# A change to a kernel

A Trainium2 kernel in raw Bass. Each change is traced through the code before it is run; then its result is given, and at the end why.

## The inputs

From the reference program:

~~~python
D_MODEL = 1024
BATCH = 1
SEQ = 1024
DEPTH = 1
SSM_HEADDIM = 64
SSM_HEADS = 16
SSM_INNER = SSM_HEADS * SSM_HEADDIM
SSM_GROUPS = 2
SSM_HPG = SSM_HEADS // SSM_GROUPS
SSM_STATE = 64
CONV_K = 4
CHUNK = 128
CONV_DIM = SSM_INNER + 2 * SSM_GROUPS * SSM_STATE
ATT_HEADS = 8
ATT_HEADDIM = 128
ATT_INNER = ATT_HEADS * ATT_HEADDIM
Q_BLOCK = 128
N_BRANCHES = 2
EPS = 1e-6
IN_SPLITS = (SSM_INNER, CONV_DIM, SSM_HEADS, ATT_INNER, ATT_INNER, ATT_INNER, ATT_INNER, ATT_HEADS, N_BRANCHES * D_MODEL)
IN_COLS = int(sum(IN_SPLITS))
CHUNK_2 = 64
D_MIX = D_MODEL
HEAD_DIM = 64
ATT_WIDTH = 3 * D_MIX // 8
ATT_HEADS_2 = ATT_WIDTH // HEAD_DIM
ATT_PAST_CHUNKS = 8
ATT_BAND = (ATT_PAST_CHUNKS + 1) * CHUNK_2
REL_CLIP = 128
ML_WIDTH = 3 * D_MIX // 8
ML_HEADS = ML_WIDTH // HEAD_DIM
CONV_WIDTH = 4
GLA_WIDTH = D_MIX - ATT_WIDTH - ML_WIDTH
GLA_HEADS = 4
GLA_DV = GLA_WIDTH // GLA_HEADS
GLA_DK = GLA_DV // 2
GLA_KW = GLA_HEADS * GLA_DK
GLA_RANK = 16
GLA_TAU = 16.0
def setup_inputs(seed=0):
    out = dict(first_inputs(seed))
    for name, value in second_inputs(seed + 1).items():
        if name != "x":
            out[name + "_2"] = value
    return out
def setup_inputs(seed=0):
    import zlib
    import numpy as np
    out = dict(_drawn_inputs(seed))
    spreads = {}
    factors = {'b_ada': 6.868,
     'norm_w': 3.819,
     'conv_b': 8.0,
     'd_skip': 129.427,
     'ssm_norm_w': 5.922,
     'b_gate': 21.34,
     'b_alpha_2': 4.986,
     'rel_bias_2': 8.0,
     'ml_norm_g_2': 3.247}
    for name, (base, spread) in spreads.items():
        noise = np.random.default_rng([zlib.crc32(name.encode()), seed]).standard_normal(out[name].shape)
        drawn = base * np.exp(spread * noise) if base else spread * noise
        out[name] = __import__('jax').numpy.asarray(drawn.astype(out[name].dtype))
    for name, factor in factors.items():
        out[name] = (out[name] * factor).astype(out[name].dtype)
    return out
~~~

## The kernel

This version passes the check below. Parts that the changes do not touch are left out, as marked.

~~~python
from contextlib import ExitStack
import concourse.bass as bass
from concourse import mybir
F32 = mybir.dt.float32
F32R = mybir.dt.float32r
ALU = mybir.AluOpType
ACT = mybir.ActivationFunctionType
AX = mybir.AxisListType
P = 128
T = 1024
D = 1024
KT = D // P
# ... lines 13 to 30 left out
PAIRS = 3
HD = 64
W2 = PAIRS * P
# ... lines 34 to 59 left out
NVEC2 = _count(VEC2, [("norm_g_2", 8), ("conv_w_2", CONV_K * 2 * PAIRS), ("b_alpha_2", 1), ("final_g_2", 8),
                      ("ml_norm_g_2", PAIRS), ("gla_norm_g_2", 2)])
# ... lines 62 to 70 left out
N_MG = N_SMALL2 + 1
N_GG = N_MG + PAIRS
N_BAND = N_GG + 2
N_ML = N_BAND + 4 * PAIRS
N_GLA = N_ML + 4 * PAIRS
N_OUT2 = N_GLA + 4
N_TILES = N_OUT2 + 10
def build(nc, io, out):
    ctx = ExitStack()
    with ctx:
# ... lines 81 to 110 left out
        ha_hi = ha("ha_hi", [P, KT, T], F32R)
        ha_lo = ha("ha_lo", [P, KT, T], F32R)
# ... lines 113 to 183 left out
        def split_hi(act, n, adv=0):
            act.wait_ge(w_loaded[n % 2], 16 * (n // 2 + 1) + 16 * adv)
            if n >= 2:
                act.wait_ge(mm_done, n - 1 + 2 * adv)
            act.activation(w_hi[:, n % 2, :, :], w_raw[:, n % 2, :, :], ACT.Copy).then_inc(hi_done, 1)
        def split_lo(dve, n, adv=0):
            dve.wait_ge(hi_done, n + 1 + 2 * adv)
            dve.tensor_tensor(w_lo[:, n % 2, :, :], w_raw[:, n % 2, :, :],
                              w_hi[:, n % 2, :, :].bitcast(F32), ALU.subtract).then_inc(lo_done, 1)
        def project(pe, n, x_hi, x_lo, adv=0, after=None):
            pe.wait_ge(lo_done, n + 1 + 2 * adv)
            if n >= 2:
                pe.wait_ge(acc_free[n % 2], n // 2 + adv)
            for k in range(KT):
                if after is not None:
                    pe.wait_ge(x_lo_done, after + k + 1)
                passes = [(w_hi, x_hi), (w_hi, x_lo), (w_lo, x_hi)]
                for i, (w, x) in enumerate(passes):
                    for h in range(2):
                        mm = pe.matmul(acc[:, n % 2, h * HALF:(h + 1) * HALF], w[:, n % 2, k, :],
                                       x[:, k, h * HALF:(h + 1) * HALF],
                                       start=(k == 0 and i == 0), stop=(k == KT - 1 and i == 2))
            mm.then_inc(mm_done, 1)
        def project_part(pe, n, part, m, adv=0):
# ... lines 208 to 212 left out
            for k in range(kpart * KT // 2, (kpart + 1) * KT // 2):
                passes = [(w_hi, ha_hi), (w_hi, ha_lo), (w_lo, ha_hi)]
# ... lines 215 to 232 left out
        class Norm:
# ... lines 234 to 236 left out
            def __init__(self, use):
                self.use = use
                self.tiles = use * KT
            def act(self, act, x, sq, root, beside=lambda f: None):
                for f in range(KT):
                    beside(f)
                    if f >= 2:
                        act.wait_ge(self.summed, self.tiles + f - 1)
                    act.activation(sq[:, f % 2, :], x[:, f, :], ACT.Square).then_inc(self.squared, 1)
                self.act_root(act, root)
# ... lines 247 to 257 left out
            def dve(self, dve, root, rstd):
                dve.wait_ge(self.rooted, self.use + 1)
                dve.reciprocal(rstd[:, :], root[:, :])
        class Softplus:
            ready = sem("softplus_u_ready")
            exped = sem("softplus_exped")
            def __init__(self, use):
                self.use = use
            def act(self, act, u, e, relu):
                act.wait_ge(self.ready, self.use + 1)
                act.activation(e, u, ACT.Abs)
                act.activation(relu, u, ACT.Relu)
                act.drain()
                act.activation(e, e, ACT.Exp, scale=-1.0).then_inc(self.exped, 1)
            def dve_ratio(self, dve, e, s, s2):
                dve.wait_ge(self.exped, self.use + 1)
                dve.tensor_scalar(s, e, 2.0, None, ALU.add)
                dve.drain()
                dve.reciprocal(s2, s)
                dve.drain()
                dve.tensor_tensor(s, e, s2, ALU.mult)
                dve.drain()
                dve.tensor_tensor(s2, s, s, ALU.mult)
                dve.drain()
            def dve_series(self, dve, relu, s, s2, p):
                dve.tensor_scalar(p, s2, 1.0 / 15, None, ALU.mult)
                for c in (13, 11, 9, 7, 5, 3):
                    dve.drain()
                    dve.scalar_tensor_tensor(p, p, 1.0 / c, s2, ALU.add, ALU.mult)
                dve.drain()
                dve.scalar_tensor_tensor(p, p, 1.0, s, ALU.add, ALU.mult)
                dve.drain()
                dve.scalar_tensor_tensor(p, p, 2.0, relu, ALU.mult, ALU.add)
# ... lines 291 to 376 left out
        def act_0(act):
# ... lines 378 to 414 left out
            split_hi(act, N_SMALL1)
# ... lines 416 to 418 left out
            for f in range(KT):
                s, b = a1[:, f:f + 1], ada[:, f:f + 1]
                act.activation(ha_hi[:, f, :], xn[:, f, :], ACT.Identity, scale=s, bias=b).then_inc(x_hi_done, 1)
# ... lines 422 to 426 left out
            split_hi(act, N_XBC)
            end_stage(act, 0)
        def pe_0(pe):
# ... lines 430 to 475 left out
            project(pe, N_SMALL1, ha_hi, ha_lo, after=LO_SPLITS[0])
# ... lines 477 to 487 left out
        def dve_0(dve):
# ... lines 489 to 521 left out
            split_lo(dve, N_SMALL1)
# ... lines 523 to 529 left out
            for f in range(KT):
# ... lines 531 to 536 left out
                dve.tensor_tensor(ha_lo[:, f, :], h_tile[:, f % 2, :], ha_hi[:, f, :].bitcast(F32),
                                  ALU.subtract).then_inc(x_lo_done, 1)
                dve.drain()
            split_lo(dve, N_XBC)
# ... lines 541 to 570 left out
        sp1 = {k: ya(f"sp1_{k}", [P, NT * SPR]) for k in ("e", "relu", "s", "s2", "p")}
        sp1_u = Region(ya.at, at_ya + big)("sp1_u", [64, T])
        softplus1 = Softplus(0)
# ... lines 574 to 581 left out
        def act_1(act):
# ... lines 583 to 585 left out
            for t in range(XBC_TILES):
                n, b = N_XBC + t, t % 2
                split_hi(act, n + 1)
# ... lines 589 to 593 left out
                if t == U_TILE:
# ... lines 595 to 597 left out
                    act.activation(sp1["relu"][:, :], u, ACT.Relu)
# ... lines 599 to 604 left out
        def pe_1(pe):
            begin_stage(pe, 1)
            for t in range(XBC_TILES):
                project(pe, N_XBC + t, ha_hi, ha_lo)
                if t == U_TILE:
                    pe.wait_ge(softplus1.ready, 1)
# ... lines 611 to 632 left out
        def dve_1(dve):
# ... lines 634 to 640 left out
            dve.drain().then_inc(softplus1.ready, 1)
            def conv(t):
                n, b = N_XBC + t, t % 2
                split_lo(dve, n + 1)
# ... lines 645 to 662 left out
            for t in range(XBC_TILES):
                conv(t)
                if t == U_TILE:
                    softplus1.dve_ratio(dve, *(sp1[k][:, :] for k in ("e", "s", "s2")))
                if t == U_TILE + 1:
                    softplus1.dve_series(dve, *(sp1[k][:, :] for k in ("relu", "s", "s2", "p")))
# ... lines 669 to 805 left out
        def act_2(act):
# ... lines 807 to 825 left out
            split_hi(act, N_Z + 1)
            exp_decay(0)
            read_tile(0, 0)
            for c in range(NCHUNK):
                act.wait_ge(x_turned, c + 1)
                act.activation(b_tok[:, :], work[:, 2, 0:P], ACT.Copy).then_inc(b_ready, 1)
                split_hi(act, N_Z + 2 * c + 2)
                read_tile(c, 1)
                split_hi(act, N_Z + 2 * c + 3)
# ... lines 835 to 839 left out
        def dve_2(dve):
# ... lines 841 to 894 left out
            split_lo(dve, N_Z + 1)
            for c in range(NCHUNK):
                weights(c)
                split_lo(dve, N_Z + 2 * c + 2)
                outputs(c)
                if c + 1 < NCHUNK:
                    segments(c + 1)
                    split_lo(dve, N_Z + 2 * c + 3)
                finish(c)
            split_lo(dve, N_GATT + 1)
# ... lines 905 to 933 left out
        def pe_3(pe):
            for b in range(2):
                project(pe, N_GATT + b, ha_hi, ha_lo)
            begin_stage(pe, 3)
            for b in range(2, 4):
                project(pe, N_GATT + b, ha_hi, ha_lo)
            project(pe, N_MIX1, ya_hi, ya_lo, after=LO_SPLITS[3])
            end_stage(pe, 3)
        def act_3(act):
            begin_stage(act, 3)
            act.drain().then_inc(ga_saved, 16)
            for j in range(2):
# ... lines 946 to 961 left out
                if j:
                    split_hi(act, N_GATT + 3)
# ... lines 964 to 969 left out
                split_hi(act, N_GATT + 2 + 2 * j)
# ... lines 971 to 976 left out
            split_hi(act, N_MIX1 + 1)
            end_stage(act, 3)
        def dve_3(dve):
            begin_stage(dve, 3)
            dve.drain().then_inc(yz_done, 2)
            for f in range(KT):
                b = f % 2
                if f and b == 0:
                    split_lo(dve, N_GATT + f // 2 + 1)
# ... lines 986 to 999 left out
            split_lo(dve, N_MIX1 + 1)
# ... lines 1001 to 1014 left out
        def pe_4(pe):
# ... lines 1016 to 1021 left out
            with pe.Fori(0, 3) as j:
                for b in range(2):
                    project(pe, N_MIX1 + 1 + b, ya_hi, ya_lo, adv=j)
            project(pe, N_FOX - 1, ya_hi, ya_lo)
            end_stage(pe, 4)
        def act_4(act):
# ... lines 1028 to 1033 left out
            with act.Fori(0, 3) as j:
                for b in range(2):
                    sigmoid(j, b)
                    split_hi(act, N_MIX1 + b + 2, adv=j)
            sigmoid(3, 0)
            split_hi(act, N_FOX)
            sigmoid(3, 1)
            end_stage(act, 4)
        def dve_4(dve):
# ... lines 1043 to 1056 left out
            with dve.Fori(0, 3) as j:
                for b in range(2):
                    mix(j, b)
                    split_lo(dve, N_MIX1 + b + 2, adv=j)
            mix(3, 0)
            split_lo(dve, N_FOX)
# ... lines 1063 to 1143 left out
        def pe_5(pe):
            for i in range(4):
                project(pe, N_FOX + i, ha_hi, ha_lo)
# ... lines 1147 to 1197 left out
        def act_5(act):
            begin_stage(act, 5)
            for i in range(4):
                n = N_FOX + i
                split_hi(act, n + 1)
# ... lines 1203 to 1205 left out
            def head(h, last=False):
# ... lines 1207 to 1222 left out
                for t in range(NT):
                    if t + 1 < NT:
                        exps(t + 1)
                    if t % 2 == 0:
                        split_hi(act, N_FOX + 5 + t // 2, adv=2 * h)
# ... lines 1228 to 1241 left out
        def dve_5(dve):
            begin_stage(dve, 5)
            dve.drain().then_inc(y_gated, 2)
            for i in range(4):
                split_lo(dve, N_FOX + i + 1)
            def head(h):
# ... lines 1248 to 1271 left out
                for t in range(NT):
# ... lines 1273 to 1277 left out
                    if t % 2 == 0:
                        split_lo(dve, N_FOX + 5 + t // 2, adv=2 * h)
# ... lines 1280 to 1299 left out
        def pe_6(pe):
            project(pe, N_MIX2, ya_hi, ya_lo, after=LO_SPLITS[5])
            begin_stage(pe, 6)
            with pe.Fori(0, 3) as j:
                for b in range(2):
                    project(pe, N_MIX2 + 1 + b, ya_hi, ya_lo, adv=j)
            project(pe, N_OUT1 - 1, ya_hi, ya_lo)
            end_stage(pe, 6)
        def act_6(act):
            begin_stage(act, 6)
            with act.Fori(0, 4) as j:
                for b in range(2):
                    split_hi(act, N_MIX2 + b + 1, adv=j)
# ... lines 1313 to 1317 left out
                    act.activation(row(ha_hi, 2 * j + b), row(merged, 2 * j + b), ACT.Copy).then_inc(x_hi_done, 1)
            end_stage(act, 6)
        def dve_6(dve):
            begin_stage(dve, 6)
            dve.drain().then_inc(gate6_used, 2)
            with dve.Fori(0, 4) as j:
                for b in range(2):
                    n = N_MIX2 + b
                    split_lo(dve, n + 1, adv=j)
# ... lines 1327 to 1334 left out
                    dve.tensor_tensor(row(ha_lo, 2 * j + b), row(merged, 2 * j + b), row(ha_hi, 2 * j + b).bitcast(F32),
# ... lines 1336 to 1369 left out
        def project_side(pe, n, h, k, first=True):
# ... lines 1371 to 1373 left out
            passes = [(w_hi, ha_hi), (w_hi, ha_lo), (w_lo, ha_hi)]
# ... lines 1375 to 1381 left out
        def sp_8(sp):
# ... lines 1383 to 1386 left out
            load_w(sp, N_MG, cols(w_in2f, MG))
            sp.wait_ge(res_done, 2 * KT + 2)
            sp.dma_start(res_scr, res[:, :, :]).then_inc(res_saved, 16)
        def pe_7(pe):
# ... lines 1391 to 1405 left out
            for n in (N_SMALL2, N_MG):
# ... lines 1407 to 1413 left out
            for k in range(KT + LAG):
# ... lines 1415 to 1419 left out
                if k >= LAG:
                    mm = project_side(pe, N_MG, 1, k - LAG, first=False)
# ... lines 1422 to 1424 left out
        def act_7(act):
# ... lines 1426 to 1439 left out
            def h2_hi(h, k):
                act.wait_ge(h2_done, KT * h + k + 1)
                act.activation(ha_hi[:, k, side(h)], h2_tile[:, k % 2, 0:HALF], ACT.Copy).then_inc(x_hi_done, 1)
            for i, (h, f) in enumerate(OUT1):
                if N_OUT1 + i + 1 == N_SMALL2:
                    act.wait_ge(w_part, 3 * 16)
                split_hi(act, N_OUT1 + i + 1)
# ... lines 1447 to 1452 left out
            split_hi(act, N_MG)
# ... lines 1454 to 1456 left out
            split_hi(act, N_MG + 1)
            end_stage(act, 7)
            end_stage(act, 8)
        def dve_7(dve):
            begin_stage(dve, 7)
            dve.drain().then_inc(res_done, 2)
            dve.memset(sums7[:, :, :], 0.0)
            dve.tensor_tensor(w_norm2[:, :], vec1[:, VEC1["final_norm_w"][0]:VEC1["final_norm_w"][1]],
                              vec2[:, VEC2["norm_g_2"][0]:VEC2["norm_g_2"][1]], ALU.mult)
            dve.drain().then_inc(squares_added, 1)
            def total(h):
                dve.drain()
                dve.scalar_tensor_tensor(sums7[:, 1, side(h)], sums7[:, 0, side(h)], EPS, sums7[:, 1, side(h)], ALU.mult, ALU.add)
                dve.drain().then_inc(dve_steps, 1)
            def invert(h):
                dve.wait_ge(norm7.rooted, norm7.use + 2 * h + 1)
                dve.reciprocal(rstd89[:, side(h)], root89[:, side(h)])
                dve.drain()
            def h2(h, k):
                dve.scalar_tensor_tensor(h2_tile[:, k % 2, 0:HALF], res[:, k, side(h)], w_norm2[:, k:k + 1], rstd89[:, side(h)],
                                         ALU.mult, ALU.mult).then_inc(h2_done, 1)
            def h2_lo(h, k):
                dve.wait_ge(x_hi_done, SPLITS[8] + KT * h + k + 1)
                dve.tensor_tensor(ha_lo[:, k, side(h)], h2_tile[:, k % 2, 0:HALF], ha_hi[:, k, side(h)].bitcast(F32),
                                  ALU.subtract).then_inc(x_lo_done, 1)
                dve.drain()
            for i, (h, f) in enumerate(OUT1):
                n = N_OUT1 + i
                split_lo(dve, n + 1)
                if h and f == 2:
                    invert(0)
                if h and f in EARLY_H2:
                    for k in EARLY_H2.get(f - 1, []):
                        h2_lo(0, k)
                    for k in EARLY_H2[f]:
                        h2(0, k)
                projected(dve, n)
                dve.wait_ge(xt_loaded[i % 2], 16 * (i // 2) + 16)
                dve.scalar_tensor_tensor(res[:, f, side(h)], acc[:, n % 2, side(h)], ada[:, 16:24][:, f:f + 1],
                                         xt_tile[:, i % 2, 0:HALF], ALU.mult, ALU.add).then_inc(acc_free[n % 2], 1)
                dve.drain().then_inc(res_done, 1)
                if i == 2 * KT - 1:
                    h2_lo(0, KT - 1)
                dve.wait_ge(norm7.squared, norm7.tiles + i + 1)
                dve.tensor_tensor(sums7[:, :, side(h)], sums7[:, :, side(h)], sq7[:, :, 0:HALF], ALU.add).then_inc(squares_added, 1)
                if f == KT - 1:
                    total(h)
            split_lo(dve, N_MG)
            invert(1)
            h2(1, 0)
            for k in range(KT):
                if k + 1 < KT:
                    h2(1, k + 1)
                h2_lo(1, k)
            split_lo(dve, N_MG + 1)
            end_stage(dve, 7)
            end_stage(dve, 8)
        def pool_7(pool):
            begin_stage(pool, 7)
            for i, (h, f) in enumerate(OUT1):
                pool.wait_ge(res_done, i + 1)
                pool.dma_start(xt_tile[:, i % 2, 0:HALF], xt_scr[:, f, side(h)]).then_inc(xt_loaded[i % 2], 16)
            end_stage(pool, 7)
            end_stage(pool, 8)
        b_gla = Region(at_arena, arena_end)("b_gla", [P, NCHUNK, 1 + CHUNK])
        keep = Region(at_arena + (NCHUNK * (1 + CHUNK) * 4 + 31) // 32 * 32, arena_end)
        B_tok = keep("B_tok", [P, NT, 8])
        em_tok = keep("em_tok", [P, NT, 8])
        PAD = 3
        nxt = keep("nxt", [P, 4, T + 8])
        nxt_t = nxt[:, :, PAD:PAD + T]
        at_arena2 = keep.at
        y2 = Region(at_ya + big, at_ya + 2 * big)("y2", [P, KT, T])
        ar = Region(at_arena2, arena_end)
        spa = {k: ar(f"spa_{k}", [P, T]) for k in ("u", "e", "relu", "s", "s2", "p")}
        bias_rows = ar("bias_rows", [P, 3 * P])
        bias_tile = ar("bias_tile", [P, BANDW])
        bias_moved = sem("bias_moved")
        rel_rev = io["rel_bias_2"].rearrange("a h r -> (a h) r")
        ar = Region(at_ya, at_ya + big)
        spm = {k: ar(f"spm_{k}", [32, T]) for k in ("u", "lf", "m", "s")}
        spm_tok = {k: ar(f"spm_tok_{k}", [P, NT * 32]) for k in ("e", "relu", "s", "s2")}
        ga_t = Region(ar.at, at_ya + big)("ga_t", [P, T])
# ... lines 1540 to 1550 stand in the diff
            for j in range(2):
                load_w(sp, N_GG + j, cols(w_in2f, GG + P * j))
# ... lines 1553 to 1577 stand in the diff
            split_hi(act, N_BAND)
            act.wait_ge(gates_dve, M_READY)
            act.activation(em9[:, :], m9[:, :], ACT.Exp, scale=-1.0).then_inc(gates_act, 1)
            projected(act, N_GG + 1)
            act.activation(y2[:, 7, :], acc[:, (N_GG + 1) % 2, :], ACT.Silu).then_inc(acc_free[(N_GG + 1) % 2], 1)
            act.wait_ge(gates_pe, GATES_TURNED)
            for dst, bank in ((B_tok, 2), (em_tok, 3)):
                act.activation(dst[:, :, :], work[:, bank, 0:NT * 32].rearrange("p (t h) -> p t h", h=32)[:, :, 0:8], ACT.Copy)
            for i in range(4):
                n = N_BAND + i
                split_hi(act, n + 1)
                projected(act, n)
                act.activation(nxt_t[:, i, :], acc[:, n % 2, :], ACT.Copy).then_inc(acc_free[n % 2], 1)
            act.drain().then_inc(nxt_ready, 4)
# ... lines 1592 to 1604 stand in the diff
            project(pe, N_MG + 2, ha_hi, ha_lo)
            pe.wait_ge(gates_dve, P_READY)
            for i in range(NT):
                mm = pe.transpose(work[0:32, 2 + i // 4, i % 4 * P:(i % 4 + 1) * P], spm_tok["e"][:, i * 32:(i + 1) * 32],
                                  ident[:, :])
            mm.then_inc(gates_pe, 1)
            project(pe, N_GG, ha_hi, ha_lo)
            project(pe, N_GG + 1, ha_hi, ha_lo)
            pe.wait_ge(gates_dve, AB_READY)
            pe.wait_ge(gates_act, EM_READY)
            for src, bank in ((spm["u"], 2), (em9, 3)):
                for i in range(NT):
                    mm = pe.transpose(work[:, bank, i * 32:(i + 1) * 32], src[:, i * P:(i + 1) * P], ident[0:32, 0:32])
            mm.then_inc(gates_pe, 1)
            for i in range(4):
                project(pe, N_BAND + i, ha_hi, ha_lo)
            end_stage(pe, 9)
        def dve_9(dve):
            begin_stage(dve, 9)
# ... lines 1624 to 1640 stand in the diff
            dve.tensor_scalar(lf[:, :], work[0:32, 2:4, :].rearrange("p a b -> p (a b)"), -1.0, None, ALU.mult)
            dve.drain()
            dve.tensor_tensor_scan(f9[:, :], lf[:, :], zero_col[0:32, :].to_broadcast([32, T]), 0.0, ALU.add, ALU.add)
            dve.tensor_tensor_scan(m9[:, :], lf[:, :], ig9[:, :], 0.0, ALU.add, ALU.max).then_inc(gates_dve, 1)
            dve.drain()
# ... lines 1646 to 1653 stand in the diff
            dve.drain()
# ... lines 1655 to 1661 stand in the diff
                    dve.drain().then_inc(gates_dve, 1)
            end_stage(dve, 9)
        def pool_9(pool):
            begin_stage(pool, 9)
            pool.memset(b_gla[:, :, 0:1], 0.0)
            pool.memset(nxt[:, :, 0:PAD], 0.0)
            with pool.Fori(0, ML_HEADS) as h:
                pool.dma_start(bias_rows[:, P - 1:3 * P - 1],
                               rel_rev[bass.ds(h, 1), 0:2 * P].rearrange("a r -> (a r)").partition_broadcast(P)
                               ).then_inc(bias_moved, 16)
                wait_here(pool, bias_moved, 64 * h + 16)
                pool.tensor_copy(bias_rows[:, 0:P - 1], bias_rows[:, P - 1:P].to_broadcast([P, P - 1]))
                pool.tensor_copy(bias_rows[:, 3 * P - 1:3 * P], bias_rows[:, P - 1:P])
                pool.tensor_copy(bias_tile[:, 0:3 * P], bias_rows[:, P - 1:P].to_broadcast([P, 3 * P]))
                pool.drain()
                pool.dma_start(skew_scr.rearrange("(q w) -> q w", w=3 * P), bias_rows[:, :]).then_inc(bias_moved, 16)
                wait_here(pool, bias_moved, 64 * h + 32)
                pool.dma_start(bias_tile[:, 3 * P:BANDW],
                               skew_scr[P - 1:P - 1 + P * (3 * P - 1)].rearrange("(q w) -> q w", w=3 * P - 1)[:, 0:2 * P]
                               ).then_inc(bias_moved, 16)
                wait_here(pool, bias_moved, 64 * h + 48)
                pool.memset(bias_tile[0:HD, BANDW - HD:BANDW], MASKED)
                pool.memset(bias_tile[HD:P, 0:HD], MASKED)
                pool.drain()
                pool.dma_start(bias_scr[bass.ds(h, 1), :, :].rearrange("a q w -> q (a w)"), bias_tile[:, :]
                               ).then_inc(bias_moved, 16)
                wait_here(pool, bias_moved, 64 * h + 64)
            pool.wait_ge(gates_dve, RSTD8_READY)
            pool.dma_start(root8_scr, root8[:, :]).then_inc(sums_saved, 16)
            pool.wait_ge(gates_dve, AB_READY)
            pool.dma_start(ml_a_scr, spm["s"][0:8, :]).then_inc(sums_saved, 16)
            pool.wait_ge(sums_saved, 64)
            end_stage(pool, 9)
        ar = Region(at_arena2, arena_end)
        bq = ar("bq", [P, T])
        bk = ar("bk", [P, T])
        bv_tok = ar("bv_tok", [P, NT, P])
        band_max = ar("band_max", [P, 2 * NT])
        band_sum = ar("band_sum", [P, 2 * NT])
        band_inv = ar("band_inv", [P, 2 * NT])
        ar = Region(at_ya, at_ya + big)
        band_bias = ar("band_bias", [P, 2, BANDW])
        band_p = ar("band_p", [P, 4, BANDW])
        band_pt = ar("band_pt", [P, 2, BAND_TILES, P])
        att_tok = ar("att_tok", [P, 2 * NT, HD])
        BU = 2 * NT
        FILLS = FILLS2 + 4 * FOX_HEADS
        bias_loaded, band_gated = sem("bias_loaded"), sem("band_gated")
        V5, U5 = FOX_HEADS, FOX_HEADS * NT
        C5 = FOX_HEADS * FC
        N5 = 4 * (FOX_HEADS + 1)
        tok_done, feat_turned = sem("tok_done"), sem("feat_turned")
        HD_SCALE = float(HD) ** -0.5
        def band_tiles(u):
            return min(u // 2, BAND_TILES - 1) + 1
        def band_chunks(u):
            first = sum(1 if band_tiles(v) <= 4 else 2 for v in range(u))
            n = band_tiles(u)
            return [(first, 0, n)] if n <= 4 else [(first, 0, 3), (first + 1, 3, n)]
        def pair_chunks(m):
            first = band_chunks(2 * m)[0][0]
            spans = [(a, b) for _, a, b in band_chunks(2 * m)]
            return [[(first + 2 * i + r, 2 * m + r, a, b) for r in range(2)] for i, (a, b) in enumerate(spans)]
        BC = band_chunks(BU)[0][0]
        def sp_10(sp):
            for i, off in enumerate((AQ, AK, AV, AG)):
                load_w(sp, N_BAND + i, cols(w_in2f, off))
            with sp.Fori(0, PAIRS - 1) as p:
                for i, off in enumerate((AQ, AK, AV, AG)):
                    load_w(sp, N_BAND + 4 + i, cols(w_in2f, off + P + P * p), adv=2 * p)
        def pool_10(pool):
            begin_stage(pool, 10)
            with pool.Fori(0, PAIRS) as p:
                wait_here(pool, band_gated, p + 1)
                pool.dma_start(band_bias[:, :, :], bias_scr[bass.ds(2 * p, 2), :, :].rearrange("h q w -> q h w")
                               ).then_inc(bias_loaded, 16)
            end_stage(pool, 10)
        def pe_10(pe):
            begin_stage(pe, 10)
            with pe.Fori(0, PAIRS) as p:
                def fill(q):
                    project_part(pe, N_BAND + 4 + q // 4, q % 4, FILLS + 4 * p + q // 4, adv=2 * p)
# ... lines 1744 to 1795 left out
        def act_10(act):
            begin_stage(act, 10)
            with act.Fori(0, PAIRS) as p:
# ... lines 1799 to 1803 left out
                def read_next(h):
                    i, half = divmod(h, 2)
                    read_half(act, N_BAND + 4 + i, half, FILLS + 4 * p + i, nxt_t[:, i, :], adv=2 * p)
# ... lines 1807 to 1811 left out
                for u in range(BU):
                    if u % 4 == 1:
                        split_hi(act, N_BAND + 5 + u // 4, adv=2 * p)
# ... lines 1815 to 1823 left out
        def dve_10(dve):
            begin_stage(dve, 10)
            dve.drain().then_inc(band_gated, 1)
            with dve.Fori(0, PAIRS) as p:
# ... lines 1828 to 1832 left out
                for m in range(NT):
# ... lines 1834 to 1846 left out
                    if m % 2 == 1:
                        split_lo(dve, N_BAND + 5 + m // 2, adv=2 * p)
# ... lines 1849 to 1885 left out
        V10, U10, C10, FILLS10 = V5 + PAIRS, U5 + PAIRS * BU, C5 + PAIRS * BC, FILLS + PAIRS * 4
# ... lines 1887 to 1907 left out
        def sp_11(sp):
            for i, off in enumerate((MQ, MK, MV, MO)):
                load_w(sp, N_ML + i, cols(w_in2f, off))
            with sp.Fori(0, PAIRS - 1) as p:
                for i, off in enumerate((MQ, MK, MV, MO)):
                    load_w(sp, N_ML + 4 + i, cols(w_in2f, off + P + P * p), adv=2 * p)
        def pool_11(pool):
# ... lines 1915 to 1917 left out
            with pool.Fori(0, PAIRS) as p:
# ... lines 1919 to 1930 left out
        def pe_11(pe):
            begin_stage(pe, 11)
            with pe.Fori(0, PAIRS) as p:
# ... lines 1934 to 1951 left out
                pe.wait_ge(nxt_ready, N5 + 4 * (PAIRS + 1) + 4 * p)
# ... lines 1953 to 1977 left out
                pe.wait_ge(tok_done, PAIRS + p + 1)
# ... lines 1979 to 1982 left out
        def act_11(act):
            begin_stage(act, 11)
            with act.Fori(0, PAIRS) as p:
# ... lines 1986 to 1994 left out
                split_hi(act, N_ML + 5, adv=2 * p)
# ... lines 1996 to 2006 left out
                split_hi(act, N_ML + 6, adv=2 * p)
# ... lines 2008 to 2011 left out
                split_hi(act, N_ML + 7, adv=2 * p)
# ... lines 2013 to 2017 left out
                split_hi(act, N_ML + 8, adv=2 * p)
# ... lines 2019 to 2023 left out
            for a in range(2):
                act.drain().then_inc(acc_free[a], 4 * PAIRS)
            end_stage(act, 11)
        def dve_11(dve):
            begin_stage(dve, 11)
            dve.drain().then_inc(ml_gated, 1)
            with dve.Fori(0, PAIRS) as p:
                dve.wait_ge(nxt_ready, N5 + 4 * (PAIRS + 1) + 4 * p)
                for i in range(2):
                    conv_taps(dve, ml_conv[:, i, :], lambda k: nxt[:, i, k:k + T],
                              lambda k: vec2[:, VEC2["conv_w_2"][0] + 2 * PAIRS * k + PAIRS * i:][:, bass.ds(p, 1)]
                              ).then_inc(ml_conved, 1)
                    if i == 0:
                        split_lo(dve, N_ML + 5, adv=2 * p)
                for jb in range(NT):
# ... lines 2039 to 2045 left out
                    if jb in (0, 1, 4):
                        split_lo(dve, N_ML + 6 + (0, 1, 4).index(jb), adv=2 * p)
# ... lines 2048 to 2070 left out
                dve.wait_ge(feat_turned, PAIRS + p + 1)
# ... lines 2072 to 2112 left out
        V11 = V10 + PAIRS
        b_now = b_gla[:, :, 1:1 + CHUNK]
        b_ref = b_gla[:, :, 0:CHUNK].rearrange("p c (s t) -> p c s t", t=SUB)[:, :, :, 0:1]
        NXT_READY = N5 + 4 * (2 * PAIRS + 1)
        FILLS11 = FILLS10 + 4 * PAIRS
# ... lines 2118 to 2170 left out
        def pe_12(pe):
# ... lines 2172 to 2237 left out
            for i in range(2):
                pe.wait_ge(tok_done, 2 * PAIRS + 1 + i)
# ... lines 2240 to 2244 left out
        def act_12(act):
# ... lines 2246 to 2288 left out
            act.wait_ge(ss_ready, PAIRS + 1)
            act.activation(root12[:, :], ss12[:, :], ACT.Sqrt, bias=eps_col[:, :], scale=1.0 / GLA_DV).then_inc(root_ready, 1)
            split_hi(act, N_TAIL)
# ... lines 2292 to 2294 left out
            split_hi(act, N_TAIL + 1)
            end_stage(act, 12)
        y2_ready = sem("y2_ready")
        def dve_12(dve):
# ... lines 2299 to 2392 left out
            dve.wait_ge(root_ready, PAIRS + 1)
# ... lines 2394 to 2400 left out
            def gate(i):
                dve.wait_ge(feat_turned, 2 * PAIRS + 1 + i)
# ... lines 2403 to 2409 left out
            split_lo(dve, N_TAIL)
# ... lines 2411 to 2414 left out
            split_lo(dve, N_TAIL + 1)
# ... lines 2416 to 2424 left out
        TURNED12, ROOTED12, HALVES12, PARTS12 = 2 * PAIRS + 2, PAIRS + 1, FILLS11 + KT, 2 * KT
# ... lines 2426 to 2590 left out
~~~

## The check

Each version is built for the chip and then run in the instruction-level simulator with its race detector on. The run must end, and the outputs must be finite and agree with the reference within bounds. A version can fail by a data race, a semaphore race, a deadlock, NaN or inf, wrong values, a read of memory that it has not written, or a refusal by the build. The simulator fills memory that was never written with NaN and refuses most reads of bytes that still belong to an earlier tile. The race detector takes semaphore waits and drains, with what follows from them, as order. Queue order serves between TensorE's matmuls and transposes, except in the row-tile case below; on another engine it does not order a compute instruction's write after an earlier compute instruction's read, whatever the distance. It also counts as data races, when nothing orders them, two engines on one PSUM bank and 32-partition quadrant, reads included; two matmuls from different row tiles of one tiling mode into one bank and quadrant; and two Pool instructions in which different Q7 cores both read or both write the same 16 partitions, the cores being counted from each operand's start partition. A wait on an engine's compute instruction covers its earlier compute instructions. Most reads of SBUF or PSUM bytes last written under another tensor's name are refused, padding included.

## Change 1, to the kernel above

~~~diff
--- before.py
+++ after.py
@@ -1540,11 +1540,11 @@
         ig9 = ar("ig9", [32, T])
         f9 = ar("f9", [32, T])
         m9, em9 = spm["m"], spm["lf"]
-        softplus_al, softplus_ml = Softplus(1), Softplus(2)
+        softplus_ml, softplus_al = Softplus(1), Softplus(2)
         gates_act, gates_pe, gates_dve = sem("gates_act"), sem("gates_pe"), sem("gates_dve")
         GATES_READ, EM_READY = 1, 2
         ALPHA_MUL, U_TURNED, P_TURNED, GATES_TURNED = 1, 2, 3, 4
-        U_READY, P_READY, M_READY, AB_READY, RSTD8_READY = 1, 2, 3, 4, 5
+        P_READY, M_READY, AB_READY, RSTD8_READY = 1, 2, 3, 4
         def sp_9(sp):
             for j in range(1, PAIRS):
                 load_w(sp, N_MG + j, cols(w_in2f, MG + P * j))
@@ -1553,25 +1553,24 @@
         def act_9(act):
             begin_stage(act, 9)
             def silu_gate(n, i):
-                if n > N_MG + 1:
-                    split_hi(act, n + 1)
                 projected(act, n)
                 act.activation(y2[:, i, :], acc[:, n % 2, :], ACT.Silu).then_inc(acc_free[n % 2], 1)
             act.wait_ge(res_saved, 16)
             act.activation(ig9[:, :], acc[0:32, N_SMALL2 % 2, :], ACT.Identity, bias=gate_bias2[0:32, :])
             act.activation(ga_t[64:64 + GLA_RANK, :], acc[64:64 + GLA_RANK, N_SMALL2 % 2, :], ACT.Copy)
             act.drain().then_inc(gates_act, 1)
-            softplus_al.act(act, spa["u"][:, :], spa["e"][:, :], spa["relu"][:, :])
             silu_gate(N_MG, 3)
             split_hi(act, N_MG + 2)
+            split_hi(act, N_GG)
             act.wait_ge(gates_pe, U_TURNED)
             u = work[:, 2, 0:NT * 32]
             act.activation(spm_tok["e"][:, :], u, ACT.Abs)
             act.activation(spm_tok["relu"][:, :], u, ACT.Relu)
             act.drain()
             act.activation(spm_tok["e"][:, :], spm_tok["e"][:, :], ACT.Exp, scale=-1.0).then_inc(softplus_ml.exped, 1)
-            for j in range(1, PAIRS):
-                silu_gate(N_MG + j, 3 + j)
+            silu_gate(N_MG + 1, 4)
+            softplus_al.act(act, spa["u"][:, :], spa["e"][:, :], spa["relu"][:, :])
+            silu_gate(N_MG + 2, 5)
             split_hi(act, N_GG + 1)
             projected(act, N_GG)
             act.activation(y2[:, 6, :], acc[:, N_GG % 2, :], ACT.Silu).then_inc(acc_free[N_GG % 2], 1)
@@ -1592,13 +1591,13 @@
             end_stage(act, 9)
         def pe_9(pe):
             begin_stage(pe, 9)
+            project(pe, N_MG + 1, ha_hi, ha_lo)
             pe.wait_ge(gates_act, GATES_READ)
             for h in range(2):
                 mm = pe.matmul(work[:, h, :], w_alpha[64:64 + GLA_RANK, :],
                                ga_t[64:64 + GLA_RANK, h * HALF:(h + 1) * HALF], start=True, stop=True)
             mm.then_inc(gates_pe, 1)
-            project(pe, N_MG + 1, ha_hi, ha_lo)
-            pe.wait_ge(gates_dve, U_READY)
+            pe.wait_ge(softplus_ml.ready, softplus_ml.use + 1)
             for i in range(NT):
                 mm = pe.transpose(work[:, 2, i * 32:(i + 1) * 32], spm["u"][:, i * P:(i + 1) * P], ident[0:32, 0:32])
             mm.then_inc(gates_pe, 1)
@@ -1624,17 +1623,17 @@
             dve.wait_ge(gates_act, GATES_READ)
             dve.tensor_scalar(spm["u"][:, :], acc[32:64, N_SMALL2 % 2, :], gate_bias2[32:64, :], -1.0, ALU.add,
                               ALU.mult).then_inc(acc_free[N_SMALL2 % 2], 1)
-            dve.drain().then_inc(gates_dve, 1)
+            dve.drain().then_inc(softplus_ml.ready, 1)
+            split_lo(dve, N_MG + 2)
             dve.wait_ge(gates_pe, ALPHA_MUL)
             dve.tensor_scalar(spa["u"][:, :], work[:, 0:2, :].rearrange("p a b -> p (a b)"),
                               vec2[:, VEC2["b_alpha_2"][0]:VEC2["b_alpha_2"][1]], -1.0, ALU.add, ALU.mult)
             dve.drain().then_inc(softplus_al.ready, 1)
-            split_lo(dve, N_MG + 2)
-            softplus_al.dve_ratio(dve, *(spa[k][:, :] for k in ("e", "s", "s2")))
             split_lo(dve, N_GG)
             softplus_ml.dve_ratio(dve, *(spm_tok[k][:, :] for k in ("e", "s", "s2")))
             softplus_ml.dve_series(dve, *(spm_tok[k][:, :] for k in ("relu", "s", "s2", "e")))
             dve.drain().then_inc(gates_dve, 1)
+            softplus_al.dve_ratio(dve, *(spa[k][:, :] for k in ("e", "s", "s2")))
             split_lo(dve, N_GG + 1)
             dve.wait_ge(gates_pe, P_TURNED)
             lf = spm["lf"]
@@ -1646,8 +1645,9 @@
             dve.tensor_tensor(spm["u"][:, :], ig9[:, :], f9[:, :], ALU.subtract)
             dve.tensor_tensor(spm["s"][:, :], f9[:, :], m9[:, :], ALU.subtract)
             dve.drain().then_inc(gates_dve, 1)
+            split_lo(dve, N_BAND)
             softplus_al.dve_series(dve, *(spa[k][:, :] for k in ("relu", "s", "s2", "p")))
-            split_lo(dve, N_BAND)
+            split_lo(dve, N_BAND + 1)
             dve.drain()
             la = spa["u"]
             dve.tensor_scalar(la[:, :], spa["p"][:, :], -1.0 / GLA_TAU, None, ALU.mult)
@@ -1655,7 +1655,7 @@
             for c in range(NCHUNK):
                 dve.tensor_tensor_scan(b_gla[:, c, 1:1 + CHUNK], la[:, c * CHUNK:(c + 1) * CHUNK],
                                        zero_col[:, :].to_broadcast([P, CHUNK]), 0.0, ALU.add, ALU.add)
-            for i in range(4):
+            for i in range(1, 4):
                 split_lo(dve, N_BAND + i + 1)
                 if i == 1:
                     dve.reciprocal(root8[:, :], root8[:, :])
~~~

### Trace

**Step 1. Inventory of the diff.**
- Setup: `softplus_ml` takes use 1 and `softplus_al` use 2. `U_READY` goes; `P_READY, M_READY, AB_READY, RSTD8_READY` become 1 to 4 on `gates_dve`.
- `act_9`: the split inside `silu_gate` goes. `split_hi(act, N_GG)` stands before the U_TURNED wait. `softplus_al.act` moves between `silu_gate(N_MG + 1, 4)` and `silu_gate(N_MG + 2, 5)`. Touched: w_hi, spa, `y2[:, 4]`, `y2[:, 5]`, `hi_done`, `exped`.
- `pe_9`: `project(pe, N_MG + 1, ...)` moves ahead of the GATES_READ wait; the U transposes wait on `softplus_ml.ready`. Touched: acc, work banks 0 to 2.
- `dve_9`, first part: the drain after `spm["u"]` increments `softplus_ml.ready`; `split_lo(N_MG + 2)` moves before the ALPHA_MUL wait; al's `dve_ratio` moves after the P_READY drain.
- `dve_9`, second part: `split_lo(N_BAND)` goes before al's series, `split_lo(N_BAND + 1)` after it.
- `dve_9`, last loop: `range(1, 4)`.

**Step 2. Do the shared softplus counts match the new uses?** `ready` and `exped` are class attributes, shared by all uses. After stage 1, `ready` is 1 from the drain in `dve_1`, and use 0 accounts for one `exped`. In `dve_9` the drain after `spm["u"]` makes `ready` 2, and the drain after `spa["u"]` makes it 3. PE waits for `softplus_ml.use + 1` = 2; `softplus_al.act` waits for 3. On ACT, the ml Exp gives `exped` 2 and the al Exp gives 3. DVE's ml ratio waits for 2, its al ratio for 3. All `ready` increments come from DVE and all `exped` increments from ACT, each in one order, so no wait can be met by the wrong one.

**Step 3. `gates_dve`.** The U_READY increment is gone. The drain after the ml series gives 1 = P_READY. The scan into `m9` gives 2 = M_READY. The drain after `spm["u"]` and `spm["s"]` gives 3 = AB_READY. The drain at `i == 1` gives 4 = RSTD8_READY. `range(1, 4)` still includes 1. Pool waits for 4, then 3; both are reached. Printed waits use the names.

**Step 4. Weight split sequence.** Let N_MG = m, so N_GG = m+3 and N_BAND = m+5. Stage 7 splits m and m+1 on both engines. ACT now splits m+2, m+3, m+4, m+5, then m+6 to m+9 in the band loop. DVE splits m+2, m+3, m+4, m+5, m+6, then i = 1, 2, 3 give m+7, m+8, m+9. None is skipped or repeated, so `hi_done` and `lo_done` still equal n+1 after tile n.

**Step 5. Can the early `split_hi(N_GG)` overwrite weights in use?** Its slot is that of m+1. It waits `mm_done >= n - 1` = m+2, which is `project(m+1)` complete. That project itself waited `lo_done >= m+2`, so DVE's read of the same `w_hi` slot is also over. DVE's write of `w_lo` for m+3 follows `hi_done >= m+4`, hence the same point. For the load, the raw slot's previous splits ended in stage 7; the guard in `load_w` is not printed, but its call order is unchanged.

**Step 6. Does the moved project lose the protection of GATES_READ?** Tile m+1 uses the acc slot of N_SMALL2 = m-1. ACT reads partitions 0:32 and 64:80 of it, then does `act.drain().then_inc(gates_act, 1)`. DVE waits GATES_READ, reads 32:64 and on that read increments `acc_free[N_SMALL2 % 2]`. `project` waits `acc_free[n % 2] >= n // 2`. Tiles of that parity up to m-1 number exactly (m+1)//2, with DVE's release the last one. ACT's reads therefore precede the matmul through DVE. The x operands were already consumed by N_MG's second-half passes in `pe_7`. This closes both race and collision.

**Step 7. Alpha matmul and transposes.** PE still waits GATES_READ before reading `ga_t`. Alpha, in rows 64:80, writes work banks 0 and 1; the project writes acc; the U transposes, in rows 0:32, write bank 2. No bank is shared across row tiles among them. The transposes' source `spm["u"]` is drained before `ready` 2. P transposes rewrite banks 2 and 3 after P_READY, which DVE gives after `exped` 2. The ml Exp stands after an ACT drain that follows both reads of bank 2, so that overwrite is ordered too.

**Step 8. Is there a cycle at the front?** ACT: GATES_READ, silu of m, hi m+2, then hi m+3 needs project m+1. PE: project m+1 needs only DVE's acc release, which needs GATES_READ. DVE: release, `ready` 2, lo m+2 (ACT supplies it), ALPHA_MUL (PE, after project m+1), `ready` 3, lo m+3. PE then turns U, ACT leaves U_TURNED and issues the ml Exp. DVE does ml ratio and series, P_READY. ACT does silu of m+1, then al.act with `ready` 3 already given before lo m+3. DVE's al ratio gets `exped` 3. Every arrow points backward to something reachable.

**Step 9. And at the back?** DVE's lo m+4 needs hi m+4, which needs project m+2; that has lo m+2 and the acc slot freed by silu of m. PE passes P_READY, then project m+3, with lo m+3 and acc from silu of m+1. ACT then splits m+5 before its M_READY wait, so DVE's earlier `split_lo(N_BAND)` cannot block on M_READY, which DVE gave earlier anyway. `split_lo(N_BAND + 1)` needs hi m+6, behind GATES_TURNED, which needs AB_READY and EM_READY. DVE gives AB_READY before that split. Project m+4 has lo m+4 and acc from the `y2[:, 6, :]` activation. No cycle.

**Step 10. Buffers of the delayed alpha softplus.** `spa["u"]` is written and drained before `ready` 3. ACT reads it, and DVE overwrites it as `la` only after its al ratio waited for `exped` 3, which covers Abs and Relu. `s` and `s2` are drained at the end of the ratio; the splits and ml work touch other names. The series ends in `spa["p"]`; `split_lo(N_BAND + 1)` and then `dve.drain()` precede its read. `spm["u"]` is overwritten after U_TURNED, ACT, `exped` 2, so PE's read is over. The `y2` indices 4 and 5 match the old `3 + j`.

**Step 11. Legality.** No new operand form or allocation appears; the moved instructions keep their engines and shapes.

**Step 12. Weighing.** No fault follows from any printed line. The riskiest change is PE writing N_SMALL2's acc slot without its own GATES_READ wait; `.then_inc(acc_free[N_SMALL2 % 2], 1)` after DVE's GATES_READ wait closes it. What remains open is only the left-out use of these semaphores. The version is expected to pass.

Verdict before the run: it passes the check (chance of passing: 93 in 100).

### Result

The version passed the check. It also gave the right result on a Trainium2 chip.

## Why change 1 passed

A near version deadlocked:

~~~text
DeadlockException: Deadlock detected!
simulate(): machine quiescent with 8 timeline(s) still parked — deadlock:
  The program has branches, so an instruction said to be still to come may never run.
  Core 0: ACT is stuck at I-1877 (Activation, kernel.py:268): softplus_u_ready (Sem116) is 2 and must be >= 3. Everything found on this core that adds to it has run; DVE I-9816 (Drain, just before kernel.py:191) is the last in program order.
[cut]
~~~

From that version to this one:

~~~diff
--- before.py
+++ after.py
@@ -1545,5 +1545,5 @@
         GATES_READ, EM_READY = 1, 2
         ALPHA_MUL, U_TURNED, P_TURNED, GATES_TURNED = 1, 2, 3, 4
-        U_READY, P_READY, M_READY, AB_READY, RSTD8_READY = 1, 2, 3, 4, 5
+        P_READY, M_READY, AB_READY, RSTD8_READY = 1, 2, 3, 4
         def sp_9(sp):
             for j in range(1, PAIRS):
@@ -1598,5 +1598,5 @@
                                ga_t[64:64 + GLA_RANK, h * HALF:(h + 1) * HALF], start=True, stop=True)
             mm.then_inc(gates_pe, 1)
-            pe.wait_ge(gates_dve, U_READY)
+            pe.wait_ge(softplus_ml.ready, softplus_ml.use + 1)
             for i in range(NT):
                 mm = pe.transpose(work[:, 2, i * 32:(i + 1) * 32], spm["u"][:, i * P:(i + 1) * P], ident[0:32, 0:32])
@@ -1624,5 +1624,5 @@
             dve.tensor_scalar(spm["u"][:, :], acc[32:64, N_SMALL2 % 2, :], gate_bias2[32:64, :], -1.0, ALU.add,
                               ALU.mult).then_inc(acc_free[N_SMALL2 % 2], 1)
-            dve.drain().then_inc(gates_dve, 1)
+            dve.drain().then_inc(softplus_ml.ready, 1)
             split_lo(dve, N_MG + 2)
             dve.wait_ge(gates_pe, ALPHA_MUL)
~~~

The weakest place is the shared `ready` semaphore. `Softplus` holds it as a class attribute, and `softplus_al` is now use 2, so its `act.wait_ge(self.ready, self.use + 1)` asks for 3. Stage 1 leaves 1. The drain after `spm["u"]`, now `dve.drain().then_inc(softplus_ml.ready, 1)`, makes 2, and the drain after `spa["u"]` makes 3. PE's `pe.wait_ge(softplus_ml.ready, softplus_ml.use + 1)` asks for 2. DVE makes both stage 9 increments in that order, so each wait gets its own value.

In the near version that first drain still incremented `gates_dve`. With the uses already swapped, the alpha drain brought the count only to 2. The message shows this: ACT stuck with softplus_u_ready at 2 and needing 3, and everything found that adds to it already run. The `U_READY` removal belongs with this: with no increment for it, `gates_dve` must number P_READY to RSTD8_READY as 1 to 4, as the drains and the scan give them. Keeping the old numbers without that increment would stop PE at its P_READY wait, which would ask for 2 with `gates_dve` at 1 while DVE waits for P_TURNED (not run). The deciding rule, a wait needs enough increments, follows from the code and is confirmed by the message.

The trace in hindsight. Step 2 decided it, with 2 and 3 counted correctly; step 3 closed the renumbering. Two slips. Step 8, "needs only DVE's acc release": `project` for m+1 also waits `lo_done` m+2, given by `split_lo(dve, N_MG + 1)` in `dve_7`. Step 9, "acc from the `y2[:, 6, :]` activation": that frees tile m+3; tile m+4 takes the slot freed by `silu_gate(N_MG + 2, 5)`, tile m+2. Both waits are still met. Step 5 rested partly on the unprinted `load_w` guard. The pass settles in the simulator the doubt left on the left-out uses; the chip result was right in its run.

To carry over. When instances that share a counting semaphore swap use numbers, recount every increment against each `use + 1` wait, and check that a lower use which once signalled elsewhere now adds its own increment.
